# A change to a kernel

A Trainium2 kernel in raw Bass. Each change is traced through the code before it is run; then its result is given, and at the end why.

## The inputs

From the reference program:

~~~python
D_MODEL = 1024
BATCH = 1
SEQ = 512
DEPTH = 1
DEC_BATCH = 8
DEC_SEQ = 16
PAST_LEN = 512
CHUNK = 64
D_CONV = 1024
CONV_W = 3
N_RET_HEADS = 4
RET_DK = 256
RET_DV = 512
D_RET_QK = N_RET_HEADS * RET_DK
D_RET_V = N_RET_HEADS * RET_DV
D_FF = 2816
ROPE_BASE = 10000.0
LN_EPS = 1e-5
GN_EPS = 1e-6
ALPHA = (2 * DEPTH) ** 0.25
BETA = (8 * DEPTH) ** -0.25
SPLITS = (D_CONV, D_CONV, D_CONV, D_RET_QK, D_RET_QK, D_RET_V, D_RET_V, D_MODEL, D_MODEL)
D_IN = sum(SPLITS)
kernel_name = "hybrid_shortconv_retention_macaron_deepnorm_step"
_drawn_inputs = setup_inputs
def setup_inputs(seed: int = 0) -> dict:
    key = jax.random.key(seed)
    ks = jax.random.split(key, 24)
    f32 = jnp.float32
    def nrm(k, shape, scale):
        return jax.random.normal(k, shape, f32) * scale
    def gain(k):
        return 1.0 + nrm(k, (DEPTH, D_MODEL), 0.02)
    def bias(k):
        return nrm(k, (DEPTH, D_MODEL), 0.02)
    col_scale = jnp.concatenate([
        jnp.full((n,), BETA if i in (2, 5) else 1.0, f32) for i, n in enumerate(SPLITS)])
    return {
        "x_prompt": nrm(ks[0], (BATCH, SEQ, D_MODEL), 1.0),
        "x_sample": nrm(ks[1], (DEC_BATCH, DEC_SEQ, D_MODEL), 1.0),
        "cache_conv": nrm(ks[2], (DEPTH, DEC_BATCH, CONV_W - 1, D_CONV), 1.0),
        "state_ret": nrm(ks[3], (DEPTH, DEC_BATCH, N_RET_HEADS, RET_DK, RET_DV), 1.0),
        "ln1_g": gain(ks[4]),
        "ln1_b": bias(ks[5]),
        "ffn1_w_up": nrm(ks[6], (DEPTH, D_MODEL, 2 * D_FF), D_MODEL ** -0.5),
        "ffn1_w_down": nrm(ks[7], (DEPTH, D_FF, D_MODEL), BETA * D_FF ** -0.5),
        "w_in": nrm(ks[8], (DEPTH, D_MODEL, D_IN), D_MODEL ** -0.5) * col_scale,
        "conv_w": nrm(ks[9], (DEPTH, CONV_W, D_CONV), CONV_W ** -0.5),
        "w_conv_br": nrm(ks[10], (DEPTH, D_CONV, D_MODEL), BETA * D_CONV ** -0.5),
        "w_ret_br": nrm(ks[11], (DEPTH, D_RET_V, D_MODEL), BETA * D_RET_V ** -0.5),
        "w_out": nrm(ks[12], (DEPTH, D_MODEL, D_MODEL), BETA * D_MODEL ** -0.5),
        "ln2_g": gain(ks[13]),
        "ln2_b": bias(ks[14]),
        "ffn2_w_up": nrm(ks[15], (DEPTH, D_MODEL, 2 * D_FF), D_MODEL ** -0.5),
        "ffn2_w_down": nrm(ks[16], (DEPTH, D_FF, D_MODEL), BETA * D_FF ** -0.5),
        "ln3_g": gain(ks[17]),
        "ln3_b": bias(ks[18]),
    }
def setup_inputs(seed=0):
    import zlib
    import numpy as np
    out = dict(_drawn_inputs(seed))
    spreads = {}
    factors = {'ln2_g': 2.717, 'ln2_b': 2.836, 'ln3_g': 2.875, 'ln3_b': 2.903}
    for name, (base, spread) in spreads.items():
        noise = np.random.default_rng([zlib.crc32(name.encode()), seed]).standard_normal(out[name].shape)
        drawn = base * np.exp(spread * noise) if base else spread * noise
        out[name] = __import__('jax').numpy.asarray(drawn.astype(out[name].dtype))
    for name, factor in factors.items():
        out[name] = (out[name] * factor).astype(out[name].dtype)
    return out
~~~

## The kernel

This version passes the check below. Parts that the changes do not touch are left out, as marked.

~~~python
from contextlib import ExitStack
import concourse.bass as bass
import numpy as np
from concourse import mybir
D = 1024
NP, NS_, TS = 512, 8, 16
NT = NP + NS_ * TS
TT = NT // 128
PT = NP // 128
HALF = NT // 2
KT = D // 128
D_FF = 2816
# ... lines 13 to 15 left out
H, DK, DV = 4, 256, 512
PAST_LEN = 512
ALPHA = 2.0 ** 0.25
LN_EPS, GN_EPS = 1e-5, 1e-6
ROPE_BASE = 10000.0
EARLY = 3
# ... lines 22 to 31 left out
NQRAW = 2
# ... lines 33 to 71 left out
    def add(self, k=1):
# ... lines 73 to 116 left out
EARLY_PIECES = [(t, q) for t in range(EARLY) for q in range(2)]
LATE_PIECES = [(t, q) for q in range(2) for t in range(EARLY, TT)]
def transposed_bank(b, t, q):
    return b if t < EARLY else (b + 5 + LATE_PIECES.index((t, q))) % 8
def bank_roles(b):
    return (0, 6, 7) if b == 6 else (b, (b + 1) % 8, (b + 2) % 8)
def build_layer(nc, a):
# ... lines 124 to 126 left out
    with ctx:
        def sb(name, shape, dt=f32):
            return ctx.enter_context(nc.sbuf_tensor(name, shape, dt))
        def sem(name):
            return ctx.enter_context(nc.semaphore(name))
        z = sb("z", [128, TT, D])
        xh_at = (nc.sbuf_base + 31) // 32 * 32
# ... lines 134 to 136 left out
        assert xl_at == xh_at + 4 * KT * NT
        raw_at = (nc.sbuf_base + 31) // 32 * 32
        raw = sb("raw", [128, NSPL, D])
        wl = nc.alloc_sbuf_tensor_at("wl", [128, NSPL, D], f32r, offset=raw_at)
        wh = sb("wh", [128, NSPL, D], f32r)
        ident = sb("ident", [128, 128])
        mv = sb("mv", [128, TT + 1, 2])
        stats = sb("stats", [128, TT + 1, 12])
        rt = sb("rt", [128, 4, TT + 1])
# ... lines 146 to 153 left out
        class Region:
            def __init__(self, at=slab):
                self.at = at
            def take(self, name, shape, dt=f32):
                at = self.at
                self.at += -(-4 * int(np.prod(shape[1:])) // 32) * 32
                assert self.at <= end, (name, self.at, end)
                return nc.alloc_sbuf_tensor_at(name, shape, dt, offset=at)
            def level_with(self, other_at):
                self.at += (other_at - self.at) % LEVEL
        fm = Region()
        lng, lnb = fm.take("lng", [128, D]), fm.take("lnb", [128, D])
        after_ln = fm.at
        fz = Region(slab)
# ... lines 168 to 179 stand in the diff
        xin = Region(h_at).take("xin", [128, KT, NT])
        ct = [nc.alloc_sbuf_tensor_at(f"ct{n}", [128, 4, NT], f32, offset=at + 4 * HALF)
              for n, at in enumerate((xh_at, xl_at))]
        def quad_tile(n):
            return ct[n][:, :, 0:HALF]
        pm = Region(h_at)
# ... lines 186 to 189 left out
        hm = Region()
# ... lines 191 to 196 left out
        om = Region(og_at)
        ogh, ogl = om.take("ogh", [128, 4, NT], f32r), om.take("ogl", [128, 4, NT], f32r)
        qx = hm.take("qx", [128, 2, 144])
        gate_r = Region(xh_at).take("gate_r", [128, KT, NT])
        mix = Region(xl_at).take("mix", [128, KT, NT])
        vh_at = hm.at
        vh, vl = hm.take("vh", [128, PT, DV], f32r), hm.take("vl", [128, PT, DV], f32r)
        vs = hm.take("vs", [128, DV])
        on5 = Region(hm.at).take("on5", [128, DV])
        kd = hm.take("kd", [128, 2, DK])
        knh, knl = hm.take("knh", [128, PT, DK], f32r), hm.take("knl", [128, PT, DK], f32r)
# ... lines 208 to 211 left out
        ogt = Region(hm.at).take("ogt", [128, 1280])
        sc = hm.take("sc", [128, 1424])
        rot = Region(rot_at).take("rot", [128, 2, NT])
        on = Region(hm.at).take("on", [128, 5, DV])
        qkr = Region(hm.at)
        q_raw, k_raw = qkr.take("q_raw", [128, 2, NT]), qkr.take("k_raw", [128, 2, NT])
        hm.level_with(vh_at)
        sch, scl = hm.take("sch", [128, 1280], f32r), hm.take("scl", [128, 1280], f32r)
        rope = Region(hm.at).take("rope", [128, 2, NT])
        sk = Region(hm.at)
        k4 = [sk.take(n, [128, DK], f32r) for n in ("k4h", "k4l")]
        sv = Region(hm.at + 2 * 4 * NT)
        v4 = [sv.take(n, [128, DV], f32r) for n in ("v4h", "v4l")]
# ... lines 225 to 230 stand in the diff
        raw_loaded = [sem(f"raw_loaded{i}") for i in range(NSPL)]
        hi_loaded = [sem(f"hi_loaded{i}") for i in range(NSPL)]
        chunk_split = sem("chunk_split")
        raw_half, hi_half, low_half = ([sem(f"{name}_half{n}") for n in range(len(SPLIT))]
                                       for name in ("raw", "hi", "low"))
        halves = slice(0, D // 2), slice(D // 2, D)
# ... lines 237 to 246 left out
        psum_full, psum_free = sem("psum_full"), sem("psum_free")
        x_in = [sem(f"x_in{n}") for n in range(len(X_PIECES))]
        consts_in, z_in, ln_in, table_in, rope_in, cache_in = (
            sem(n) for n in ("consts_in", "z_in", "ln_in", "table_in", "rope_in", "cache_in"))
# ... lines 251 to 265 left out
        z_ready = sem("z_ready")
        root_asked = sem("root_asked")
        head_ready = sem("head_ready")
        packed = sem("packed")
        keys_masked = sem("keys_masked")
        conv_ready = sem("conv_ready")
# ... lines 272 to 277 stand in the diff
            return of[:, k * w:(k + 1) * w]
        def quad_source(n, what):
            if what in (S12, S3, S4):
                return qs[:, 0:2, :] if what == S12 else qs[:, 2 if what == S3 else 3, :]
            r = qraw[:, 2 * (n % NQRAW) + (what != A11), :]
            return r[:, 512:1024] if what == A22 else r[:, 0:512]
        def quad_slot(of, what):
            at = SLOT[what]
            return of[:, at:at + 2, :] if what == S12 else of[:, at, :]
        def by_tile(v):
            return v.rearrange("p m (h c) -> p (m h) c", h=2)
        def tiles_of(v):
# ... lines 290 to 295 stand in the diff
            return v.rearrange("p (a b) -> p a b", a=2)
        def one(v):
            return v.rearrange("p o k -> p (o k)")
        def gated_parts(n):
            dp, pt = (n // 2, n % 2) if n < 4 else (n - 4, None)
            dvs = slice(2 * dp, 2 * dp + 2)
# ... lines 302 to 314 left out
        def _(sync):
            ck, qk = Count(), Count()
            def load(n):
                for _ in range(n):
# ... lines 319 to 321 left out
                    if c in SPLIT:
                        sync.dma_start(raw[:, c % NSPL, halves[0]], a["weights"][c][:, halves[0]]
                                       ).then_inc(raw_half[SPLIT.index(c)], 16)
                        sync.dma_start(raw[:, c % NSPL, halves[1]], a["weights"][c][:, halves[1]]
# ... lines 326 to 339 left out
            def load_x(n):
                half, ks = X_PIECES[n]
                c, f = slice(half * HALF, (half + 1) * HALF), slice(ks[0], ks[-1] + 1)
# ... lines 343 to 366 left out
            def spill(q):
# ... lines 368 to 370 left out
                if is_gate(q):
                    sync.wait_ge(gate_made, gates_made(q))
                    at = 2 * int(what[2])
                    dst = a["gate_c" if what[1] == "c" else "gate_r"][:, at:at + 2, :]
                else:
                    sync.wait_ge(psum_free, PROJ_BANKS + 3 * (q + 1))
                    dst = a["qk"][j, "qk".index(what)]
                sync.dma_start(dst, tiles_of(ctp[q % 2])).then_inc(spilled[q % 2], 16)
            def projections():
                load(3)
                for t0, t1 in ((0, EARLY), (EARLY, TT)):
                    sync.wait_ge(z_ready, t1)
# ... lines 383 to 408 left out
            sync.wait_ge(psum_full, HEADS_BANKS + (H - 1) * HEAD_BANKS + U_T)
            for n in range(KT // 2):
                ms = slice(2 * n, 2 * n + 2)
                sync.dma_start(gate_r[:, ms, :], a["gate_r"][:, ms, :]).then_inc(gate_r_in[n], 16)
                sync.dma_start(mix[:, ms, :], a["mix"][:, ms, :]).then_inc(mix_in[n], 16)
                if n in (0, 2):
# ... lines 415 to 420 stand in the diff
            ck, hk, qk = Count(FIRST_HI), Count(FIRST_HI), Count()
            def high(n):
                while hk.at < min(n, CHUNKS):
                    c = hk.at
                    if c >= NSPL:
                        pool.wait_ge(chunk_used, c - NSPL + 1)
                    if c in SPLIT:
                        pool.dma_start(wh[:, c % NSPL, halves[0]], a["weights"][c][:, halves[0]]
                                       ).then_inc(hi_half[SPLIT.index(c)], 16)
                        pool.dma_start(wh[:, c % NSPL, halves[1]], a["weights"][c][:, halves[1]]
# ... lines 431 to 434 left out
            def low():
# ... lines 436 to 438 left out
                part = slice(0, D)
                if c in SPLIT:
                    n, part = SPLIT.index(c), halves[1]
                    pool.wait_ge(raw_half[n], 16)
                    pool.wait_ge(hi_half[n], 16)
                    pool.tensor_tensor(wl[:, r, halves[0]], raw[:, r, halves[0]], wh[:, r, halves[0]].bitcast(f32),
# ... lines 445 to 450 left out
            def sums(stage):
# ... lines 452 to 454 left out
                c0, c1 = 2 * (n % NQRAW), 2 * (n % NQRAW) + 1
                for c in (c0, c1):
# ... lines 457 to 459 left out
                pool.tensor_tensor(qs[:, 0, :], qraw[:, c0, 512:1024], qraw[:, c1, 512:1024],
# ... lines 461 to 463 left out
                pool.tensor_tensor(qs[:, 2, :], qraw[:, c0, 0:512], qraw[:, c0, 512:1024],
                                   ALU.add).then_inc(pool_sums, 1)
                qk.add()
            def ffn(k):
                if k == 1:
                    high(ck(3))
                    pool.wait_ge(z_ready, TT + EARLY)
# ... lines 471 to 488 left out
            def projections():
                sums(1)
                high(ck(3))
                pool.wait_ge(z_ready, EARLY)
# ... lines 493 to 501 left out
                    sums(1)
            ffn(0)
            projections()
            for _ in range(KT - 1 + H * HEAD_CHUNKS + KT - 1):
                high(ck(2))
# ... lines 507 to 512 stand in the diff
            owed = [False]
            def mm(out, lhs, rhs, start, stop, adds=False):
                ins = nc.tensor.matmul(out, lhs, rhs, start=start, stop=stop, skip_group_check=adds)
                if owed[0]:
                    owed[0] = False
# ... lines 518 to 537 left out
            def idle_products(n, b):
                for _ in range(n):
                    mm(ps[:, b, 0:HALF], ones[:, 0:128], ones[:, :], True, True)
            def unit(w_of, x_hi, x_lo, kts, x_wait=None):
                b = bank(2)
                for half in range(2):
                    c = slice(half * HALF, (half + 1) * HALF)
                    for k in range(kts):
                        if x_wait:
                            x_wait(half, k)
                        last = mm3(ps[:, b + half, 0:HALF], w_of(k), (x_hi[:, k, c], x_lo[:, k, c]),
                                   k == 0, k == kts - 1)
                    last.then_inc(psum_full, 1)
            def by_halves(own, w_ofs, x, kts, before_half, chunk_each=False, before_unit=None,
                          before_k=None):
                for half in range(2):
                    before_half(half)
                    c = slice(half * HALF, (half + 1) * HALF)
                    for u, w_of in enumerate(w_ofs):
                        if before_unit:
                            before_unit(half, u)
                        for k in range(kts):
                            if before_k:
                                before_k(half, u, k)
                            last = mm3(ps[:, (own + 2 * u) % 8 + half, 0:HALF], w_of(k),
# ... lines 563 to 566 left out
            def unit_of_halves():
# ... lines 568 to 574 left out
                unit(lambda k: (cols(k, 128, wh[:, s, :]), cols(k, 128, wl[:, s, :])), xh, xl, KT, half_wait)
                owed[0] = True
            def unit_of_chunk(x_hi=xh, x_lo=xl, x_wait=None):
                s = chunk()
                unit(lambda k: (cols(k, 128, wh[:, s, :]), cols(k, 128, wl[:, s, :])), x_hi, x_lo, KT, x_wait)
                owed[0] = True
            def natural(n_chunks, l_hi, l_lo, before=None, ends_stage=False, led=None):
                b0 = bk.at - LEAD if led is not None else bk.at
                def product(s, k, t):
                    if k == 0:
                        bank()
                    tok, kk = slice(t * 128, (t + 1) * 128), k % 2
                    last = mm3(ps[:, (b0 + t) % 8, :], (l_hi[:, k, tok], l_lo[:, k, tok]),
                               (cols(kk, 512, wh[:, s, :]), cols(kk, 512, wl[:, s, :])),
# ... lines 589 to 591 left out
                for c in range(n_chunks - 3 * ends_stage):
                    leads = led is not None and c == 0
# ... lines 594 to 600 left out
                if ends_stage:
                    slots = []
                    for tiles in (range(EARLY), range(EARLY, TT)):
                        for n in range(3):
                            c = n_chunks - 3 + n
                            if tiles[0] == 0:
                                slots.append(chunk())
                                before(2 * c + 1)
                            for t in tiles:
                                for kk in range(2):
                                    product(slots[n], 2 * c + kk, t)
                            owed[0] = tiles[0] > 0
            def last_down(led, h0):
                b0 = bk.at - LEAD
                def product(s, half, k, t):
                    at = (t + 3 * half) if t < EARLY else 2 * EARLY + 2 * half + (t - EARLY)
                    if k == 0 and (half or t >= LEAD):
                        pe.wait_ge(psum_free, b0 + at - 7)
                    tok, kk = slice(t * 128, (t + 1) * 128), k % 2
                    last = mm3(ps[:, (b0 + at) % 8, :], (hh[:, k, tok], hl[:, k, tok]),
                               (cols(kk, 512, wh[:, s, :]), cols(kk, 512, wl[:, s, :])), k == 0, k == 3)
# ... lines 622 to 720 left out
            def ffn(first):
# ... lines 722 to 732 left out
                for g, tiles in enumerate(GROUPS):
# ... lines 734 to 741 left out
                    elif g < len(GROUPS) - 1:
                        for half in range(2):
                            natural(tiles // 2, hh, hl, lambda k: pe.wait_ge(h_ready, h0 + k + 1),
# ... lines 745 to 748 left out
            def to_T(pieces):
                kept = zr.at // TT * 2 * TT
                for t, q in pieces:
# ... lines 752 to 754 left out
                    if q == 0:
                        zr.add()
                        pe.wait_ge(z_ready, zr())
# ... lines 758 to 771 left out
            def first_units():
# ... lines 773 to 778 left out
                def late_tiles():
                    bk.at = own - 2 * (TT - EARLY)
                    pe.wait_ge(x_kept, kept + 2 * EARLY)
                    to_T(LATE_PIECES)
                    bk.add(2 * FIRST_UNITS)
                def before_unit(half, u):
                    if half == 0:
                        slots.append(chunk())
                    if half == 1:
                        pe.wait_ge(x_kept, kept + 2 * EARLY + u + 1)
# ... lines 789 to 792 left out
                def before_k(half, u, k):
                    if half == 0 and (u, k) == LATE_AT:
                        late_tiles()
                    if u == 0 and k % 4 == 0:
                        pe.wait_ge(x_low, kept + ((2 * EARLY - 1, 2 * EARLY), (2 * EARLY + TT - EARLY, 2 * TT))[half][k // 4])
# ... lines 798 to 919 left out
        def _(act):
            bk, root, ad, sn, hi, kept = (Count() for _ in range(6))
            roles, merged = {}, {}
            def result(ins):
                ad.add()
                ins.then_inc(act_done, 1)
            def copy(out, in_, **kw):
                return nc.scalar.activation(out, in_, ACT.Copy, **kw)
            def full(n=1):
                b = bk.at % 8
                bk.add(n)
                act.wait_ge(psum_full, bk())
                return b
            def ln_load(k):
                act.dma_start(lng[:, :], a[f"ln{k}_g"].to_broadcast([128, D])).then_inc(ln_in, 16)
                act.dma_start(lnb[:, :], a[f"ln{k}_b"].to_broadcast([128, D])).then_inc(ln_in, 16)
# ... lines 936 to 946 left out
            def chain_copy(n, product, out, **kw):
                act.wait_ge(chain_full, chained(n, product))
                copy(out, ps[:, roles[n][0], 0:HALF], **kw).then_inc(chain_copied, 1)
# ... lines 950 to 954 left out
            def x_hi_parts(stage):
                for j, t in enumerate((0, 2, 1, 3)):
                    act.wait_ge(t_summed, 4 * stage + j + 1)
                    copy(th[:, t, :], t32[:, t, :]).then_inc(t_hi, 1)
            def window(ffn):
                x_hi_parts(2 * ffn)
                if ffn == 0:
                    first_hi_part(3)
                    act.dma_start(z[:, 0:PT, :], a["x_prompt"].rearrange("(t p) d -> p t d", p=128)).then_inc(z_in, 16)
                    act.dma_start(z[:, PT, :], a["x_sample"]).then_inc(z_in, 16)
# ... lines 965 to 1038 left out
            def roots(c0, c1):
                root.add()
                act.wait_ge(root_asked, root())
                result(nc.scalar.activation(rt[:, 1, c0:c1], rt[:, 0, c0:c1], ACT.Sqrt))
            def roots_and_to_T():
                roots(0, EARLY)
                to_T(EARLY_PIECES)
                roots(EARLY, TT)
                to_T(LATE_PIECES)
            def to_T(pieces):
                copied = []
                for t, q in pieces:
                    b = transposed_bank(full(), t, q)
                    part = slice(4 * q, 4 * q + 4), slice(t * 128, (t + 1) * 128)
                    x = four(ps[:, b, :])
                    result(copy(xh[:, part[0], part[1]], x))
# ... lines 1055 to 1059 left out
            for n in range(1, len(X_PIECES), 2):
                half, ks = X_PIECES[n]
                c, f = slice(half * HALF, (half + 1) * HALF), slice(ks[0], ks[-1] + 1)
                act.dma_start(xin[:, f, c], a["x_T"][:, f, c]).then_inc(x_in[n], 16)
            def first_hi_part(c, part=slice(0, D)):
                act.wait_ge(raw_loaded[c % NSPL], 16 * (c // NSPL + 1))
                copy(wh[:, c % NSPL, part], raw[:, c % NSPL, part]).then_inc(first_hi, 1)
            for n, (half, ks) in enumerate(X_PIECES):
                c, f = slice(half * HALF, (half + 1) * HALF), slice(ks[0], ks[-1] + 1)
                act.wait_ge(x_in[n], 16)
                result(copy(xh[:, f, c], xin[:, f, c]))
                if n == 0:
                    first_hi_part(0, slice(0, D // 2))
                    first_hi_part(0, slice(D // 2, D))
# ... lines 1074 to 1091 left out
            def unit_gate(out):
                b = full(2)
# ... lines 1094 to 1135 left out
            def masked_keys(group):
                for bb in range(4):
                    st = 4 * group + bb
                    copy(km[:, bb, :], kp[:, st // 2, :].bitcast(f32),
                         scale=odd_even[:, st % 2:st % 2 + 1]).then_inc(keys_masked, 1)
            def state_store(i, group, slots, use):
                for n, slot in enumerate(slots):
                    act.wait_ge(psum_free, bk(use + 2 * n + 2 - bk.at))
                    act.dma_start(dram_state("ret_sample", group, slot, i),
                                  state[:, slot, :].rearrange("p (k e) -> p k e", k=2)
                                  ).then_inc(state_out[slot], 16)
            def head(i):
                u0 = bk.at
# ... lines 1149 to 1154 stand in the diff
                bk.add(U_V)
                for t in range(TT):
                    b = full()
                    result(copy(vh[:, t, :] if t < PT else v4[0][:, :], ps[:, b, :]))
                result(copy(vs[:, :], ps[:, b, :]))
                act.wait_ge(table_in, i * 16 + 16)
                for t in range(TT):
                    b = full()
                    if t >= 2:
                        act.wait_ge(psum_free, bk(-2))
                    result(copy(kd[:, t % 2, :], ps[:, b, 0:DK], scale=ht[:, HT_K + t:HT_K + t + 1]))
# ... lines 1166 to 1171 left out
                def gate(u):
                    b = full(2)
                    result(nc.scalar.activation(two(sg[:, u, :]), pair(b), ACT.Sigmoid))
                gate(0)
                gate(1)
                full()
# ... lines 1178 to 1183 left out
                for half in range(2):
                    act.wait_ge(psum_full, bk(1 + half))
                    result(nc.scalar.activation(cols(half, HALF, sg[:, 3, :]), ps[:, bk.at % 8 + half, 0:HALF],
# ... lines 1187 to 1189 left out
                for n in range(6):
                    act.wait_ge(psum_free, bk(1))
                    hi, _, tmp, _ = gated_parts(n)
                    result(copy(hi, tmp))
# ... lines 1194 to 1215 left out
                    merge_hi([4 + t])
            act.wait_ge(psum_free, bk())
            ln_load(2)
            act.wait_ge(sp_out, 16 * H)
            bk.add(2 * TT)
            roots_and_to_T()
# ... lines 1222 to 1234 stand in the diff
                act.wait_ge(state_out[slot], 32 * H)
        @block.vector
        def _(dve):
            bk, ad, st, hr, zr, root, lo = (Count() for _ in range(7))
            V = nc.vector
            def step(ins):
                st.add()
                ins.then_inc(dve_step, 1)
            def after():
                dve.wait_ge(dve_step, st())
            def full(n=1):
                b = bk.at % 8
                bk.add(n)
                dve.wait_ge(psum_full, bk())
                return b
            def act_result(n=1):
                ad.add(n)
                dve.wait_ge(act_done, ad())
            def tt(out, x, y, op):
                return V.tensor_tensor(out, x, y, op)
            def split(hi, lo, x):
                step(V.tensor_copy(hi, x))
# ... lines 1257 to 1274 left out
            def x_sums(stage):
# ... lines 1276 to 1278 left out
                n1, n2, t3, t4 = (four(t32[:, j, :]) for j in range(4))
# ... lines 1280 to 1283 left out
                V.scalar_tensor_tensor(out=n2, in0=n1, scalar=-1.0, in1=b22, op0=ALU.mult,
                                       op1=ALU.subtract).then_inc(t_summed, 1)
                dve.wait_ge(t_summed, t0 + 3)
                V.scalar_tensor_tensor(out=t4, in0=n2, scalar=-1.0, in1=b21, op0=ALU.mult,
                                       op1=ALU.subtract).then_inc(t_summed, 1)
            def x_lo_parts(stage, js=range(4)):
                dve.wait_ge(t_summed, 4 * stage + 4)
                for j, t in list(enumerate((0, 2, 1, 3)))[js[0]:js[-1] + 1]:
                    dve.wait_ge(t_hi, 4 * stage + j + 1)
                    tt(tl[:, t, :], t32[:, t, :], th[:, t, :].bitcast(f32), ALU.subtract).then_inc(t_ready, 1)
            def plain_tile(u):
                act_result()
                b = full(2)
                s = two(sig[:, :])
                tt(s, pair(b), s, ALU.mult).then_inc(psum_free, 2)
                dve.wait_ge(psum_free, bk())
                b = full(2)
                tt(two(h32[:, :]), pair(b), s, ALU.mult).then_inc(psum_free, 2)
                dve.wait_ge(psum_free, bk())
                V.memset(mv[:, TT, 0:1], 0.0).then_inc(plain_summed, 1)
                act_result()
# ... lines 1305 to 1316 left out
            def conv_prompt(j, m):
# ... lines 1318 to 1320 left out
                step(V.tensor_scalar(y[:, 0:NP], u[:, 0:NP], conv_weight(2, c), None, ALU.mult))
                for n in (1, 0):
                    late = 2 - n
                    after()
                    step(V.scalar_tensor_tensor(out=y[:, late:NP], in0=u[:, 0:NP - late], scalar=conv_weight(n, c),
                                                in1=y[:, late:NP], op0=ALU.mult, op1=ALU.add))
            def conv_sample(j):
# ... lines 1328 to 1331 left out
                for u, y, old, c in parts:
                    step(V.tensor_scalar(y, u, conv_weight(2, c), None, ALU.mult))
                for n in (1, 0):
                    late = 2 - n
                    after()
                    for u, y, old, c in parts:
                        step(V.scalar_tensor_tensor(out=y[:, :, late:TS], in0=u[:, :, 0:TS - late],
                                                    scalar=conv_weight(n, c), in1=y[:, :, late:TS],
                                                    op0=ALU.mult, op1=ALU.add))
                for n in (1, 0):
                    after()
                    for u, y, old, c in parts:
                        step(V.scalar_tensor_tensor(out=y[:, :, 0:2 - n], in0=old[:, :, n:2], scalar=conv_weight(n, c),
# ... lines 1345 to 1349 left out
            def after_projection(q):
# ... lines 1351 to 1359 left out
                if what == "cb":
                    after()
                    dve.wait_ge(gates_saved, 32)
                    tt(yr[:, 2 * j:2 * j + 2, :], tiles_of(c), tiles_of(cy),
                       ALU.mult).then_inc(conv_made, 1)
            def quad(n):
# ... lines 1366 to 1373 left out
                elif m % 2:
                    dve.wait_ge(sig_made, m // 2 + 1)
                    step(tt(quad_tile(0), quad_tile(0), quad_tile(1), ALU.mult))
# ... lines 1377 to 1389 left out
                tt(c[:, 3, :], pu[:, n % 2, 2, :], ps[:, w, 0:HALF], ALU.subtract).then_inc(c22_made, 1)
# ... lines 1391 to 1397 left out
                full(banks_of(n))
                dve.wait_ge(chain_copied, chained(n, P4))
                tt(c[:, 0:2, :], pu[:, n % 2, 0:2, :], ps[:, y:y + 2, 0:HALF], ALU.add).then_inc(psum_free, banks_of(n))
                if not projects and m % 2:
                    dve.wait_ge(psum_free, bk())
                    tt(quad_tile(1), quad_tile(0), quad_tile(1), ALU.mult).then_inc(h_summed, 1)
# ... lines 1404 to 1410 left out
            def banks_freed(n):
                bk.add(n)
                V.memset(mv[:, TT, 0:1], 0.0).then_inc(psum_free, n)
            def projections():
# ... lines 1415 to 1438 left out
                for m in range(KT):
                    if m % 2 == 0:
                        dve.wait_ge(gate_c_in[m // 2], 16)
                    b = full(2)
                    tt(two(yr[:, m, :]), pair(b), two(yr[:, m, :]), ALU.mult).then_inc(psum_free, 2)
            def ffn(k):
# ... lines 1445 to 1456 left out
                down(0.5 / ALPHA, 0, range(2))
                quad_lo_part(n, A11)
                quad_lo_part(n, S12)
                down(0.5 / ALPHA, 0, range(2, TT))
                quad_lo_part(n, A12)
                quad_lo_part(n, S3)
                down(0.5 / ALPHA, 1, range(TT - 2))
                quad_lo_part(n, A22)
                quad_lo_part(n, S4)
                down(0.5 / ALPHA, 1, range(TT - 2, TT))
                second_sum(n + 1)
                fourth_sum(n + 1)
                for g in range(1, len(GROUPS)):
# ... lines 1470 to 1472 left out
                    if g < len(GROUPS) - 1:
                        down(0.5 / ALPHA, 0)
                        down(0.5 / ALPHA, 1)
            def down(scale, half, tiles=range(TT), residual=z):
                for t in tiles:
                    b = full()
                    zt = cols(half, 512, z[:, t, :])
# ... lines 1480 to 1489 stand in the diff
                step(tt(t, inv, inv, ALU.mult))
                after()
                step(tt(t, t, rt[:, 0, c0:c1], ALU.mult))
                after()
                step(V.tensor_scalar(t, t, -0.5, 1.5, ALU.mult, ALU.add))
                after()
                step(tt(inv, inv, t, ALU.mult))
                after()
            def moments(half, tiles):
                for t in tiles:
                    step(V.bn_stats(stats[:, t, 6 * half:6 * half + 6], cols(half, 512, z[:, t, :])))
            def inv_deviation(tiles):
                after()
                for t in tiles:
                    step(V.bn_aggr(mv[:, t, :], stats[:, t, :]))
                after()
                inv_root(tiles[0], tiles[-1] + 1, LN_EPS / ALPHA ** 2)
            def scale_and_shift(tiles):
                for t in tiles:
                    step(V.scalar_tensor_tensor(out=z[:, t, :], in0=z[:, t, :], scalar=mv[:, t, 0:1],
                                                in1=lng[:, :], op0=ALU.subtract, op1=ALU.mult))
                    after()
                    V.scalar_tensor_tensor(out=z[:, t, :], in0=z[:, t, :], scalar=rt[:, 2, t:t + 1],
                                           in1=lnb[:, :], op0=ALU.mult, op1=ALU.add).then_inc(z_ready, 1)
            def end_stage(k, scale, transpose=True, after_ffn=True):
                early, late = range(EARLY), range(EARLY, TT)
                if not after_ffn:
                    moments(0, range(TT))
                else:
                    for t in early:
                        down(scale, 0, [t])
                        moments(0, [t])
                residual = z if after_ffn else z_kept
                for t in early:
                    down(scale, 1, [t], residual)
                    moments(1, [t])
                inv_deviation(early)
                dve.wait_ge(ln_in, 32 * k)
                scale_and_shift(early[:2])
                if after_ffn:
                    down(scale, 0, late)
                scale_and_shift(early[2:])
                if transpose:
                    bk.add(len(late))
                    to_T(EARLY_PIECES)
                    bk.add(-len(late) - 2 * EARLY)
                down(scale, 1, late, residual)
                if transpose:
                    bk.add(2 * EARLY)
                    transposed_freed(k, early)
                if after_ffn:
                    moments(0, late)
                moments(1, late)
                inv_deviation(late)
                scale_and_shift(late)
# ... lines 1545 to 1550 stand in the diff
                V.memset(mv[:, TT, 0:1], 0.0).then_inc(psum_free, 2 * len(tiles))
            def to_T(pieces):
                for t, q in pieces:
                    b = transposed_bank(full(), t, q)
                    act_result()
                    part = slice(4 * q, 4 * q + 4), slice(t * 128, (t + 1) * 128)
                    tt(xl[:, part[0], part[1]], ps[:, b, :].rearrange("p (a b) -> p a b", a=4),
                       xh[:, part[0], part[1]].bitcast(f32), ALU.subtract).then_inc(x_low, 1)
            def first_low_part(c, made, part=slice(0, D)):
# ... lines 1560 to 1562 left out
            V.memset(ones[:, :].bitcast(f32), 1.0).then_inc(ones_made, 1)
            for n, (half, ks) in enumerate(X_PIECES):
                c, f = slice(half * HALF, (half + 1) * HALF), slice(ks[0], ks[-1] + 1)
                act_result()
                tt(xl[:, f, c], xin[:, f, c], xh[:, f, c].bitcast(f32), ALU.subtract).then_inc(x_ready, 1)
                if n == 0:
                    first_low_part(0, 1, slice(0, D // 2))
                    first_low_part(0, 2, slice(D // 2, D))
# ... lines 1571 to 1573 left out
            end_stage(1, 0.5 / ALPHA)
            projections()
            step(V.memset(qx[:, :, 128:144], 0.0))
            step(V.memset(sc[:, 1408:1424], 0.0))
            step(V.memset(vp[96:128, :, :].bitcast(f32), 0.0))
            step(V.memset(kp[96:128, :, :].bitcast(f32), 0.0))
            dve.wait_ge(rope_in, 32)
            def rotate(raw_tile):
                after()
                step(tt(rope[:, 0, :], raw_tile[:, 0, :], cos[:, :], ALU.mult))
                step(tt(rope[:, 1, :], raw_tile[:, 0, :], sin[:, :], ALU.mult))
                step(tt(rot[:, 0, :], raw_tile[:, 1, :], sin[:, :], ALU.mult))
                step(tt(rot[:, 1, :], raw_tile[:, 1, :], cos[:, :], ALU.mult))
                after()
                step(tt(rot[:, 0, :], rope[:, 0, :], rot[:, 0, :], ALU.subtract))
                step(tt(rot[:, 1, :], rope[:, 1, :], rot[:, 1, :], ALU.add))
# ... lines 1590 to 1593 left out
            def normalise(b, c, out):
                V.tensor_scalar(out, ps[:, b, :], mv[:, c, 0:1], rt[:, 2, c:c + 1],
                                ALU.subtract, ALU.mult).then_inc(psum_free, 1)
            def signal_head():
                after()
                V.memset(rt[:, 3, 5:6], 0.0).then_inc(head_ready, 1)
            def gated(n):
                b = full()
                _, _, tmp, silu = gated_parts(n)
                if n < 4:
                    tt(tmp, ps[:, b, :].rearrange("p (t k r) -> p t k r", t=2, k=2), silu,
                       ALU.mult).then_inc(psum_free, 1)
                else:
                    tt(tmp.rearrange("p k (s r) -> p k s r", s=NS_),
                       ps[:, b, :].rearrange("p (k s r) -> p k s r", k=2, s=NS_)[:, :, :, 0:TS],
                       silu.rearrange("p k (s r) -> p k s r", s=NS_), ALU.mult).then_inc(psum_free, 1)
            def gated_lo(n):
                act_result()
                hi, lo, tmp, _ = gated_parts(n)
                step(tt(lo, tmp, hi.bitcast(f32), ALU.subtract))
            def head(i):
# ... lines 1615 to 1617 left out
                step(split(qh[:, :, :], ql[:, :, :], rot[:, :, :]))
                dve.wait_ge(table_in, i * 16 + 16)
                for d in range(2):
                    step(tt(qx[:, d, 0:128], rot[:, d, NP:NT], ht[:, HT_Q:HT_Q + 128], ALU.mult))
                rotate(k_raw)
                split(kh[:, :, :], kl[:, :, :], rot[:, :, :]).then_inc(head_ready, 1)
                for t in range(TT):
                    b = full()
                    act_result(1 if t < PT else 2)
                    hi, lo = (vh[:, t, :], vl[:, t, :]) if t < PT else (v4[0][:, :], v4[1][:, :])
                    tt(lo, ps[:, b, :], hi.bitcast(f32), ALU.subtract).then_inc(psum_free, 1)
                for t in range(TT):
                    full()
                    act_result()
                    hi, lo = (knh[:, t, :], knl[:, t, :]) if t < PT else (k4[0][:, :], k4[1][:, :])
                    split(hi, lo, kd[:, t % 2, :]).then_inc(psum_free, 1)
                for j in range(3):
                    b = full()
                    n = NP - 128 * j
                    tt(sc[:, SC0[j]:SC0[j] + n], ps[:, b, 0:n], ht[:, HT_S:HT_S + n],
                       ALU.mult).then_inc(psum_free, 1)
                b = full()
                step(tt(sc[:, SC0[3]:SC0[3] + 128], ps[:, b, 128:256], ht[:, HT_S:HT_S + 128], ALU.mult))
                tt(sc[:, SC0[4]:SC0[4] + 128], ps[:, b, 384:512], ht[:, HT_M:HT_M + 128],
                   ALU.mult).then_inc(psum_free, 1)
# ... lines 1643 to 1645 left out
                def gate(u):
                    act_result()
                    b = full(2)
                    tt(two(sg[:, u, :]), pair(b), two(sg[:, u, :]), ALU.mult).then_inc(psum_free, 2)
# ... lines 1650 to 1652 left out
                for c in range(5):
                    banks.append(full())
                    step(V.bn_stats(stats[:, c, 0:6], ps[:, banks[c], :]))
                after()
                V.memset(rt[:, 3, 0:1], 0.0)
                for c in range(5):
                    step(V.bn_aggr(mv[:, c, :], stats[:, c, 0:6]))
                after()
                inv_root(0, 5, GN_EPS)
# ... lines 1662 to 1664 left out
                b = full()
                step(V.bn_stats(stats[:, 5, 0:6], ps[:, b, :]))
                after()
                V.memset(rt[:, 3, 5:6], 0.0)
                step(V.bn_aggr(mv[:, 5, :], stats[:, 5, 0:6]))
                after()
                inv_root(5, 6, GN_EPS)
                normalise(b, 5, on5[:, :])
                def new_state(slots, loads):
                    for slot in slots:
                        dve.wait_ge(state_in[slot], i * 48 + 16 * loads)
                        for d in range(2):
                            b = full()
                            s = cols(d, DV, state[:, slot, :])
                            V.scalar_tensor_tensor(out=s, in0=s, scalar=ht[:, HT_G:HT_G + 1], in1=ps[:, b, :],
                                                   op0=ALU.mult, op1=ALU.add).then_inc(psum_free, 1)
                new_state((0, 1), 2)
                for half in range(2):
                    act_result()
                    s, b = cols(half, HALF, sg[:, 3, :]), full()
                    tt(s, ps[:, b, 0:HALF], s, ALU.mult).then_inc(psum_free, 1)
# ... lines 1686 to 1704 left out
                for d in range(2):
                    b = full()
                    V.tensor_copy(sp[:, d, :], ps[:, b, :]).then_inc(psum_free, 1)
                def branch(m):
                    b = full(2)
                    if i:
                        ins = tt(two(yr[:, m, :]), pair(b), two(yr[:, m, :]), ALU.add)
                    else:
                        ins = V.tensor_copy(two(yr[:, m, :]), pair(b))
                    ins.then_inc(psum_free, 2)
                    added[m] = bk()
                def merge(m):
# ... lines 1717 to 1720 left out
                    step(tt(yr[:, m, :], yr[:, m, :], gate_r[:, m, :], ALU.mult))
# ... lines 1722 to 1754 left out
                merge_lo(KT - 1)
            for i in range(H):
                head(i)
            for t in range(TT):
                dve.wait_ge(z_kept_in[t], 16)
# ... lines 1760 to 1766 stand in the diff
    k = np.arange(128)
    t = np.zeros((H, 128, HT_W), f)
    scale = f(DK ** -0.5)
    for h in range(H):
        diff = np.arange(NP)[None, :] - k[:, None]
        t[h, :, HT_S:HT_S + NP] = np.where(diff >= 0, np.exp(lg[h] * np.maximum(diff, 0).astype(f)), 0) * scale
        diff = k[None, :] - k[:, None]
        inside = (diff >= 0) & (k[None, :] // TS == k[:, None] // TS)
        t[h, :, HT_M:HT_M + 128] = np.where(inside, np.exp(lg[h] * np.maximum(diff, 0).astype(f)), 0) * scale
        t[h, :, HT_Q:HT_Q + 128] = np.exp(lg[h] * (k % TS + 1).astype(f))[None, :]
        for tile in range(PT):
            t[h, :, HT_K + tile] = np.exp(lg[h] * (NP - 1 - (tile * 128 + k)).astype(f)) * scale
        t[h, :, HT_K + PT] = np.exp(lg[h] * (TS - 1 - k % TS).astype(f)) * scale
# ... lines 1780 to 1783 left out
    half = DK // 2
# ... lines 1785 to 1788 left out
IN_AT = dict(zip(("cb", "cc", "ch", "q", "k", "v", "g", "gc", "gr"),
                 (int(c) for c in np.cumsum([0, D, D, D, H * DK, H * DK, H * DV, H * DV, D]))))
def quad_chunks(ffn1_up, w_in, ffn2_up):
# ... lines 1792 to 1794 left out
    for w, cs in ((ffn1_up, ffn_columns), (w_in, columns), (ffn2_up, ffn_columns)):
        for c in cs:
            for rows in (slice(0, D // 2), slice(D // 2, D)):
                blocks = [w[rows, c + m * 128:c + (m + 1) * 128].reshape(4, 128, 128) for m in range(2)]
                out.append(np.stack(blocks).transpose(2, 0, 1, 3).reshape(128, D))
    return np.stack(out)
def weight_chunks(ffn1_up, ffn1_down, w_in, w_conv, w_ret, w_out, ffn2_up, ffn2_down):
    out = []
    def tiled(w, cols):
        return w.reshape(-1, 128, cols).transpose(1, 0, 2).reshape(128, -1)
# ... lines 1805 to 1809 left out
    def ffn(up, down):
        f0 = 0
        for tiles in GROUPS:
# ... lines 1813 to 1815 left out
            if f0 + tiles < FT:
                for half in range(2):
                    natural(down, half * 512, f0, f0 + tiles)
# ... lines 1819 to 1822 left out
            f0 += tiles
# ... lines 1824 to 1835 left out
    for half in range(2):
# ... lines 1837 to 1839 left out
def kernel(x_prompt, x_sample, cache_conv, state_ret, ln1_g, ln1_b, ffn1_w_up, ffn1_w_down, w_in, conv_w,
           w_conv_br, w_ret_br, w_out, ln2_g, ln2_b, ffn2_w_up, ffn2_w_down, ln3_g, ln3_b):
# ... lines 1842 to 1845 left out
    xp, xs = arr(x_prompt)[0], arr(x_sample).reshape(NS_ * TS, D)
    x = np.concatenate([xp, xs])
    cos, sin = rope_tables()
    ins = {
# ... lines 1850 to 1859 left out
        "ln3_g": arr(ln3_g), "ln3_b": arr(ln3_b),
# ... lines 1861 to 1865 left out
    outs = {
        "y_prompt": (NP, D), "y_sample": (NS_ * TS, D), "conv_state": (128, KT, NS_ + 1, 2),
# ... lines 1868 to 1874 left out
    args["z_scratch"] = nc.dram_tensor("z_scratch", (128, TT, D), mybir.dt.float32, kind="Internal").ap()
# ... lines 1876 to 1884 left out
~~~

## The check

Each version is built for the chip and then run in the instruction-level simulator with its race detector on. The run must end, and the outputs must be finite and agree with the reference within bounds. A version can fail by a data race, a semaphore race, a deadlock, NaN or inf, wrong values, a read of memory that it has not written, or a refusal by the build. The simulator fills memory that was never written with NaN and refuses most reads of bytes that still belong to an earlier tile. The race detector takes semaphore waits and drains, with what follows from them, as order. Queue order serves between TensorE's matmuls and transposes, except in the row-tile case below; on another engine it does not order a compute instruction's write after an earlier compute instruction's read, whatever the distance. It also counts as data races, when nothing orders them, two engines on one PSUM bank and 32-partition quadrant, reads included; two matmuls from different row tiles of one tiling mode into one bank and quadrant; and two Pool instructions in which different Q7 cores both read or both write the same 16 partitions, the cores being counted from each operand's start partition. A wait on an engine's compute instruction covers its earlier compute instructions. Most reads of SBUF or PSUM bytes last written under another tensor's name are refused, padding included.

## Change 1, to the kernel above

~~~diff
--- before.py
+++ after.py
@@ -168,12 +168,12 @@
         sig, h32 = fz.take("sig", [128, NT]), fz.take("h32", [128, NT])
         pu = Region(slab).take("pu", [128, 2, 3, HALF])
         qraw = fm.take("qraw", [128, 2 * NQRAW, D])
-        fm.level_with(xh_at)
         wqh, wql = fm.take("wqh", [128, 7, 512], f32r), fm.take("wql", [128, 7, 512], f32r)
         sums_at = fm.at
         th, tl = fm.take("th", [128, 4, 4 * HALF], f32r), fm.take("tl", [128, 4, 4 * HALF], f32r)
         t32 = nc.alloc_sbuf_tensor_at("t32", [128, 4, 4 * HALF], f32, offset=fm.at - 4 * 16 * HALF)
         qs = fm.take("quad_s", [128, 4, 512])
+        fm.level_with(xh_at)
         h_at = fm.at
         hh = fm.take("hh", [128, max(GROUPS), NT], f32r)
         hl = fm.take("hl", [128, max(GROUPS), NT], f32r)
@@ -225,6 +225,8 @@
         sg = hm.take("sg", [128, 4, NT])
         sp = hm.take("sp", [128, 2, DV])
         z_kept = Region(sums_at).take("z_kept", [128, TT, D])
+        y = Region(sums_at).take("y", [128, TT, D])
+        squares = t32[:, :, 0:D]
         cm = Region(sums_at)
         zh, zl = cm.take("zh", [128, KT, NT], f32r), cm.take("zl", [128, KT, NT], f32r)
         ps = ctx.enter_context(nc.psum_tensor("ps", [128, 8, 512], f32))
@@ -272,6 +274,8 @@
         state_in = [sem(f"state_in{i}") for i in range(4)]
         state_out = [sem(f"state_out{i}") for i in range(4)]
         z_saved, y_out, conv_out, sp_out = sem("z_saved"), sem("y_out"), sem("conv_out"), sem("sp_out")
+        mean_made, scaled, y_scaled, y_biased, y_done = (
+            sem(n) for n in ("mean_made", "scaled", "y_scaled", "y_biased", "y_done"))
         ones_made = sem("ones_made")
         block = ctx.enter_context(nc.Block())
         def cols(k, w, of):
@@ -290,6 +294,8 @@
             return v[:, :, :].rearrange("p (m h) c -> p m (h c)", h=2)
         def four(v):
             return v.rearrange("p (a b) -> p a b", a=4)
+        def y_rows(t):
+            return a["y_prompt"][t * 128:(t + 1) * 128, :] if t < PT else a["y_sample"]
         def pair(b):
             return ps[:, b:b + 2, 0:HALF]
         def two(v):
@@ -415,6 +421,9 @@
                     load(1)
             load(KT)
             ffn(1)
+            for half in range(2):
+                sync.wait_ge(y_done, 2 + half)
+                sync.dma_start(cols(half, 512, y_rows(TT - 1)), cols(half, 512, y[:, TT - 1, :])).then_inc(y_out, 16)
             assert (ck.at, qk.at) == (CHUNKS, sum(QUAD_COUNT))
         @block.gpsimd
         def _(pool):
@@ -507,6 +516,10 @@
                 low()
             low()
             ffn(1)
+            pool.wait_ge(y_biased, 16)
+            for t in range(EARLY):
+                pool.wait_ge(y_scaled, t + 1)
+                pool.dma_start(y_rows(t), y[:, t, :], accum_op=ALU.add).then_inc(y_out, 16)
         @block.tensor
         def _(pe):
             ck, bk, hr, zr, hd, kc = (Count() for _ in range(6))
@@ -1149,6 +1162,9 @@
                 if i:
                     act.wait_ge(psum_free, bk())
                     table_load(i)
+                    if i == 1:
+                        act.dma_start(a["y_prompt"][0:EARLY * 128, :], a["ln3_b"].to_broadcast([EARLY * 128, D])
+                                      ).then_inc(y_biased, 16)
                     for slot in range(4):
                         act.wait_ge(state_out[slot], i * 32)
                     state_load(i, 0)
@@ -1222,13 +1238,25 @@
             act.wait_ge(z_ready, 2 * TT)
             ffn(1)
             ln_load(3)
+            def square(t):
+                act.wait_ge(mean_made, t + 1)
+                result(nc.scalar.activation(squares[:, t % 4, :], z[:, t, :], ACT.Square, bias=mv[:, t, 0:1],
+                                            accum_out=mv[:, t, 1:2]))
+            def scale(t):
+                nc.scalar.activation(y[:, t, :], y[:, t, :], ACT.Copy, scale=rt[:, 2, t:t + 1]).then_inc(y_scaled, 1)
+            for t in range(EARLY):
+                square(t)
             roots(0, EARLY)
+            act.wait_ge(scaled, 1)
+            for t in range(EARLY - 1):
+                scale(t)
+            for t in range(EARLY, TT):
+                square(t)
             roots(EARLY, TT)
-            for t in range(TT):
-                act.wait_ge(z_ready, 2 * TT + t + 1)
-                dst = a["y_prompt"][t * 128:(t + 1) * 128, :] if t < PT else a["y_sample"]
-                act.dma_start(dst, z[:, t, :]).then_inc(y_out, 16)
-            act.wait_ge(y_out, 16 * TT)
+            scale(EARLY - 1)
+            act.wait_ge(y_done, 1)
+            act.dma_start(y_rows(EARLY), y[:, EARLY, :]).then_inc(y_out, 16)
+            act.wait_ge(y_out, 16 * (TT + 1))
             act.wait_ge(conv_out, 16)
             act.wait_ge(sp_out, 16 * H)
             for slot in range(4):
@@ -1480,10 +1508,13 @@
                     V.scalar_tensor_tensor(out=zt, in0=ps[:, b, :], scalar=scale, in1=cols(half, 512, residual[:, t, :]),
                                            op0=ALU.mult, op1=ALU.add).then_inc(psum_free, 1)
                 dve.wait_ge(psum_free, bk())
-            def inv_root(c0, c1, eps):
+            def inv_root(c0, c1, eps, per=None):
                 var, r, inv, t = mv[:, c0:c1, 1], rt[:, 1, c0:c1], rt[:, 2, c0:c1], rt[:, 3, c0:c1]
                 root.add()
-                V.tensor_scalar(rt[:, 0, c0:c1], var, eps, None, ALU.add).then_inc(root_asked, 1)
+                if per is None:
+                    V.tensor_scalar(rt[:, 0, c0:c1], var, eps, None, ALU.add).then_inc(root_asked, 1)
+                else:
+                    V.tensor_scalar(rt[:, 0, c0:c1], var, per, eps, ALU.mult, ALU.add).then_inc(root_asked, 1)
                 act_result()
                 step(V.reciprocal(inv, r))
                 after()
@@ -1545,6 +1576,49 @@
                 if transpose:
                     to_T(LATE_PIECES)
                     transposed_freed(k, late)
+            def last_norm(scale):
+                early, late = range(EARLY), range(EARLY, TT)
+                def summed(half, t):
+                    b = full()
+                    zt = cols(half, 512, z[:, t, :])
+                    V.scalar_tensor_tensor(out=zt, in0=ps[:, b, :], scalar=scale, in1=zt, op0=ALU.mult, op1=ALU.add,
+                                           accum_out=stats[:, t, half:half + 1]).then_inc(psum_free, 1)
+                def mean(t):
+                    dve.wait_ge(psum_free, bk())
+                    V.tensor_scalar(mv[:, t, 0:1], stats[:, t, 0:1], stats[:, t, 1:2], -1.0 / D,
+                                    ALU.add, ALU.mult).then_inc(mean_made, 1)
+                def with_gain(t):
+                    dve.wait_ge(mean_made, t + 1)
+                    step(V.scalar_tensor_tensor(out=y[:, t, :], in0=z[:, t, :], scalar=mv[:, t, 0:1],
+                                                in1=lng[:, :], op0=ALU.add, op1=ALU.mult))
+                def inv_deviation_of(tiles):
+                    act_result(len(tiles))
+                    inv_root(tiles[0], tiles[-1] + 1, LN_EPS / ALPHA ** 2, 1.0 / D)
+                def scale_and_bias(t, halves):
+                    for c in halves:
+                        V.scalar_tensor_tensor(out=y[:, t, c], in0=y[:, t, c], scalar=rt[:, 2, t:t + 1],
+                                               in1=lnb[:, c], op0=ALU.mult, op1=ALU.add).then_inc(y_done, 1)
+                for t in early:
+                    summed(0, t)
+                dve.wait_ge(ln_in, 32 * 3)
+                for t in early:
+                    summed(1, t)
+                    mean(t)
+                    if t:
+                        with_gain(t - 1)
+                with_gain(EARLY - 1)
+                inv_deviation_of(early)
+                V.memset(rt[:, 3, TT:TT + 1], 0.0).then_inc(scaled, 1)
+                for t in late:
+                    summed(0, t)
+                for t in late:
+                    summed(1, t)
+                    mean(t)
+                for t in late:
+                    with_gain(t)
+                inv_deviation_of(late)
+                scale_and_bias(EARLY, (slice(0, D),))
+                scale_and_bias(EARLY + 1, (slice(0, 512), slice(512, D)))
             def transposed_freed(k, tiles):
                 dve.wait_ge(x_low, 2 * TT * (k - 1) + 2 * (tiles[-1] + 1))
                 dve.wait_ge(x_kept, 2 * TT * (k - 1) + 2 * (tiles[-1] + 1))
@@ -1760,7 +1834,7 @@
                 down(1.0 / ALPHA, 0, [t], z_kept)
             end_stage(2, 1.0 / ALPHA, after_ffn=False)
             ffn(1)
-            end_stage(3, 0.5 / ALPHA, transpose=False)
+            last_norm(0.5 / ALPHA)
 def decay_tables():
     f = np.float32
     lg = np.log(f(1.0) - f(2.0) ** (f(-5.0) - np.arange(H, dtype=f))).astype(f)
~~~

### Trace

1. The hunks in order.
- `fm.level_with(xh_at)` moves from before `wqh` to before `h_at`; the addresses of `wqh`, `wql`, `th`, `tl`, `t32`, `qs`, `sums_at` shift.
- New tensor `y` [128, 5, 1024] at `sums_at`; `squares = t32[:, :, 0:D]`.
- New semaphores `mean_made`, `scaled`, `y_scaled`, `y_biased`, `y_done`.
- Helper `y_rows(t)`.
- Sync stores the two halves of `y[:, 4, :]` after `y_done` 2 and 3, on `y_out`.
- Pool makes accumulating DMAs of `y[:, 0..2, :]` into `y_prompt`, after `y_biased` and `y_scaled`.
- Act, at head 1, writes `ln3_b` broadcast into `y_prompt[0:384]`, on `y_biased`.
- Act tail: `square`, `scale`, store of tile 3, `y_out` wait of 96.
- `inv_root` gains `per`.
- Vector `last_norm` replaces `end_stage(3, ...)`.

2. Layout. Sizes per partition: `th` and `tl` are 4 × 1280 × 4 = 20480 bytes each. `y` is 5 × 1024 × 4 = 20480 bytes, so it covers exactly `th`. `t32` starts at `fm.at - 4 * 16 * HALF` = 20480 bytes back, which is `tl`. So `y` and `squares` are disjoint: `squares[:, r, :]` is 1024 of 1280 columns in row r of the `tl` bytes. `hh` now starts level with `xh_at`, and `wqh` directly after `qraw`. The value of `LEVEL` and the slab's end are left out, so no total can be formed. All `fm` tensors keep their order; `z_kept`, `zh`, `zl` follow `sums_at` together, and `xin`, `pm` follow `h_at`. Fixed overlaps with `hm` tensors shift, but heads and FFN are separate phases.

3. Are the old readers of `th` and `tl` finished when `y` and `squares` are written? They are matmul operands of the second FFN's up products. `with_gain(0)` follows `summed(1, 1)`, whose `full()` waits `psum_full` for a last-group down product. TensorE matmuls complete in program order, as the Trainium skill's page "TensorE: Matmul & The Clock Gate" states, and the check lets a wait cover earlier instructions. `square(0)` waits `mean_made >= 1`, raised after `dve.wait_ge(psum_free, bk())` and the `full()` waits of `summed(0, 0)` to `summed(1, 0)`, which are for last-group down products too. Both writes come after the last reads. `y` is first written by `with_gain` under its own name before `scale` or any DMA reads it; `squares` is never read.

4. Bank order. The old stage consumed early half 0 (3 banks), early half 1 (3), late half 0 (2), late half 1 (2). `last_norm` consumes the same order, and each `summed` adds 1 to `psum_free`: 10 in all, as before.

5. `stats` and `mv`. `summed(0, t)` writes `stats[:, t, 0]`, `summed(1, t)` writes `stats[:, t, 1]`; `mean(t)` first waits `psum_free >= bk()`, which includes both. Earlier reads of `stats` by `bn_aggr` in stage 2 were followed by `after()`. `mean` passes two fp32 pointer-capable operands: `stats[:, t, 0:1]` as input, `stats[:, t, 1:2]` as pointer, −1/D as immediate; it yields −mean. `square(t)` computes (z − mean)² and writes the sum to `mv[:, t, 1]`, different bytes from `mv[:, t, 0]`, which Act and Vector both only read after `mean(t)`. `inv_root` with `per = 1/D` gives var + eps. y = (z − mean)·g·inv + b matches the old formula.

6. `act_done` counts. Act issues results: square 0, 1, 2; root early; square 3, 4; root late: 7. Vector: `act_result(3)`, 1 in `inv_root`, `act_result(2)`, 1: 7. `scale` does not use `result`. `root_asked` rises twice on each side. The counts agree.

7. `squares` slots. t % 4 gives 0, 1, 2, 3, 0. Does square(4) rewrite row 0 unordered after square(0)? Act passes `act.wait_ge(root_asked, ...)` in `roots(0, 3)`, which Vector raises after `act_result(3)` covered square(0). The write-after-write is ordered.

8. `scale` on Act. `scale(0)`, `scale(1)` follow `act.wait_ge(scaled, 1)`. The memset raising `scaled` follows the last `after()` in `inv_root`, which covers `with_gain(0..2)` and the write of `rt[:, 2, 0:3]`. It writes `rt[:, 3, 5]`; earlier memsets there in the heads are covered by later Vector self-waits. `scale(2)` reads `rt[:, 2, 2]` while Vector writes `rt[:, 2, 3:5]` and `rt[:, 3, 3:5]`: disjoint columns. `y[:, 2]` is disjoint from `y[:, 3]`, `y[:, 4]`.

9. Late tiles. `scale_and_bias` reads `y[:, 3]`, `y[:, 4]` after `after()` in `inv_root`, covering the `with_gain` steps. `y_done` reaches 1 (tile 3), 2 (tile 4 columns 0:512), 3 (512:1024), all from Vector in order. Act waits 1, Sync waits 2 and 3. The half-1 write touches columns that the half-0 store does not read. `lng`, `lnb` are behind `ln_in >= 96`.

10. Bias by accumulation. The Trainium skill's page "DMA: Bandwidth & Descriptors" allows accumulation only from GpSimd and warns that an accumulating DMA must wait for an earlier DMA's semaphore. Pool issues it, after `pool.wait_ge(y_biased, 16)`, which has a single DMA behind it. The three destinations are rows 0:128, 128:256, 256:384, disjoint; tile 3 goes to 384:512 as a plain store. The broadcast is DRAM to DRAM with a repeated source, outer dimension 384, contiguous rows of 1024. `y_scaled` rises 1, 2, 3 for t = 0, 1, 2 in Act's order, matching `t + 1`.

11. `y_out`. Increments: Pool 3, Act 1, Sync 2: 6 × 16 = 96 = `16 * (TT + 1)`. The only wait is for the full total, so no partial count can meet it.

12. Removed waits. Act no longer waits `z_ready` 11..15, and Vector no longer raises them; `z` is no longer stored. Pool's `wait_ge(z_ready, TT + EARLY)` is 8, still reached. TensorE's `to_T` is not used after stage 3. `ln_load(3)` stands where it stood.

13. Deadlock? Vector: mean 0..2, waits squares; Act squares need only `mean_made`. Act waits `scaled`, raised before late work. Late `summed` needs TensorE, which waits only on `psum_free` from earlier banks (`b0 + at - 7`, at most `b0 + 2`). Act's square(3), square(4) need means 4 and 5, which need nothing from Act. `scale(2)` precedes the `y_done` wait. No cycle appears.

14. Neighbours with `accum_out`. `summed` uses one PSUM and one SBUF tensor input, which is legal. Consecutive accumulating instructions write different columns. The reduction operator and initial value of the Vector accumulator output for `scalar_tensor_tensor` are set by the builder; the Trainium skill does not say.

15. Forecast. No fault follows from the printed lines. The riskiest new accesses are the accumulating stores onto the bias rows, closed by `pool.wait_ge(y_biased, 16)`, and the writes of `y` and `squares` over `th` and `tl`, closed by the `psum_full` waits before `mean_made`. The moved alignment and the accumulator semantics remain the open points. The version should pass.

Verdict before the run: it passes the check (chance of passing: 66 in 100).

### Result

The version failed with a semaphore race.

~~~text
SemaphoreRace: Activation (I-16593) increments semaphore 202:y_out from 48 to 64 and is not ordered after Pool (I-20248)'s wait for it >= 48, which can be met by Pool (I-1674) (incremented it to 16), Pool (I-1676) (incremented it to 32), Pool (I-1678) (incremented it to 48) and also by Pool (I-1676) (incremented it to 32), Pool (I-1678) (incremented it to 48) and this update: on hardware the wait may pass after either.
~~~

## Trying a fix

The message names four increments of `y_out`. Pool's accumulating stores raise it by 16 each, to 48, and Activation's store of tile 3 raises it from 48 to 64. Pool (I-20248) waits for 48; no printed Pool line does, and its number follows every engine's code, so it is likely added at the end for Pool's own three DMAs. The store by Activation is ordered after neither that wait nor all three Pool stores: it waits for `y_done`. Two Pool increments plus this one also make 48, so step 11's single wait is refuted. The change set this off by putting three issuers on `y_out`. A repair must give each issuer its own count; Sync's two stores share the slip. Activation still waits for all six.

~~~diff
--- before.py
+++ after.py
@@ -275,6 +275,6 @@
         state_out = [sem(f"state_out{i}") for i in range(4)]
         z_saved, y_out, conv_out, sp_out = sem("z_saved"), sem("y_out"), sem("conv_out"), sem("sp_out")
-        mean_made, scaled, y_scaled, y_biased, y_done = (
-            sem(n) for n in ("mean_made", "scaled", "y_scaled", "y_biased", "y_done"))
+        mean_made, scaled, y_scaled, y_biased, y_done, y_added, y_halves = (
+            sem(n) for n in ("mean_made", "scaled", "y_scaled", "y_biased", "y_done", "y_added", "y_halves"))
         ones_made = sem("ones_made")
         block = ctx.enter_context(nc.Block())
@@ -424,5 +424,5 @@
             for half in range(2):
                 sync.wait_ge(y_done, 2 + half)
-                sync.dma_start(cols(half, 512, y_rows(TT - 1)), cols(half, 512, y[:, TT - 1, :])).then_inc(y_out, 16)
+                sync.dma_start(cols(half, 512, y_rows(TT - 1)), cols(half, 512, y[:, TT - 1, :])).then_inc(y_halves, 16)
             assert (ck.at, qk.at) == (CHUNKS, sum(QUAD_COUNT))
         @block.gpsimd
@@ -520,5 +520,5 @@
             for t in range(EARLY):
                 pool.wait_ge(y_scaled, t + 1)
-                pool.dma_start(y_rows(t), y[:, t, :], accum_op=ALU.add).then_inc(y_out, 16)
+                pool.dma_start(y_rows(t), y[:, t, :], accum_op=ALU.add).then_inc(y_added, 16)
         @block.tensor
         def _(pe):
@@ -1257,5 +1257,7 @@
             act.wait_ge(y_done, 1)
             act.dma_start(y_rows(EARLY), y[:, EARLY, :]).then_inc(y_out, 16)
-            act.wait_ge(y_out, 16 * (TT + 1))
+            act.wait_ge(y_out, 16)
+            act.wait_ge(y_added, 16 * EARLY)
+            act.wait_ge(y_halves, 32)
             act.wait_ge(conv_out, 16)
             act.wait_ge(sp_out, 16 * H)
~~~

Pool's stores alone now raise `y_added` to 48, Activation's alone raises `y_out` to 16, and Sync's two raise `y_halves` to 32. Each final wait asks for its full total, so no foreign increment can meet it. Two more semaphores should fit, since `y_out` is number 202 of the 256 on the core, of which some are reserved. The remaining risk is a fault hidden behind this one, in the Vector accumulator output or the moved layout, neither yet shown correct. Chance of passing: 85 in 100.

The patched version passed the check.

The run confirms that the semaphore race is gone with separate counts; the patched version was not run on a chip. It cures the fault and gives up no printed part of the change: Act still waits for all six stores. "A repair must give each issuer its own count" asks too much: for the named wait it is enough that Pool's count stands apart. That the wait is added at the end was a guess, and so was that its number follows every engine's code: the message numbers only Pool and Activation instructions.

## Why change 1 failed

For a wait for at least a count of DMA increments, an increment that the wait did not count is safe only when it is ordered after the wait, or after the increments that the wait counted. The Trainium skill's "DMA: Bandwidth & Descriptors" gives the ground: when DMAs in flight share a semaphore, one can fill the count for another. Before the change only Act raised `y_out`. On a chip the Pool wait could pass early. Act's wait for the full total still covers all six stores, and what Pool's wait protects is not printed, so harm is unsettled.

The trace in hindsight. Step 11 went wrong: "The only wait is for the full total, so no partial count can meet it." Its sum, 6 × 16 = 96, is right, but it assumed that the waits written in the kernel are the only waits on `y_out`. The Pool wait is not in the printed lines, so the trace could not have quoted it.

The printed code did show the warning sign: a semaphore raised by Act alone came to be raised by three queues, with Pool's DMAs as the last instructions of its program and no Pool wait after them. Step 10 cited the DMA page but did not heed its advice to dedicate a semaphore to a DMA. Step 15 ranked the bias ordering and the writes over `th` and `tl` as the riskiest accesses and left this out.

The counts in steps 2 (20480 bytes), 6 (7 `act_done` results) and 13 (`b0 + 2`) hold on recount. Step 13 is wrong where it says that means 4 and 5 "need nothing from Act": in Vector's order they stand behind `inv_deviation_of(early)`, which waits for Act's first three squares and its first root. Act issues those before `square(3)`, so its conclusion that no cycle appears still holds.

To carry over. When a change lets several queues raise one semaphore, check for each wait for at least a partial count that every increment it does not count is ordered after the wait or after the increments that it counts. The message shows such a wait although no printed line writes one, so a written wait for the grand total does not close the question.
